# A change to a kernel

A Trainium2 kernel in raw Bass. Each change is traced through the code before it is run; then its result is given, and at the end why.

## The inputs

From the reference program:

~~~python
D_MODEL = 1024
BATCH = 1
SEQ = 1024
DEPTH = 2
DEC_BATCH = 1
DEC_SEQ = 32
PAST_LEN = 2048
CHUNK = 64
A_HEADS = 4
A_HEAD_DIM = 64
A_WIDTH = A_HEADS * A_HEAD_DIM
A_CHUNK = 128
B_HEADS = 8
B_KV_HEADS = 2
HEAD_DIM = 64
B_WIDTH = B_HEADS * HEAD_DIM
B_KV_WIDTH = B_KV_HEADS * HEAD_DIM
IDX_HEADS = 4
IDX_DIM = 64
TOPK_MAX = 256
Q_BLOCK = 128
ROPE_THETA = 10000.0
C_GROUPS = 4
C_WIDTH = 256
CONV_WIDTH = 31
MIX_WIDTH = A_WIDTH + B_WIDTH + C_WIDTH
D_FF = -(-(8 * D_MODEL) // (3 * 256)) * 256
N_MOD = 6
EPS = 1e-6
IN_SIZES = (2 * A_WIDTH, B_WIDTH, B_KV_WIDTH, B_KV_WIDTH, IDX_HEADS * IDX_DIM, IDX_DIM, IDX_HEADS, 2 * C_WIDTH)
N_IN = 2 * A_WIDTH + B_WIDTH + 2 * B_KV_WIDTH + IDX_HEADS * IDX_DIM + IDX_DIM + IDX_HEADS + 2 * C_WIDTH
kernel_name = 'hybrid_streaming_encoder_step'
_drawn_inputs = setup_inputs
def setup_inputs(seed: int = 0) -> dict:
    key = jax.random.key(seed)
    kk = jax.random.split(key, 26)
    nrm = lambda k, shape, s: jax.random.normal(k, shape, jnp.float32) * s
    return {
        'x_prompt': nrm(kk[0], (BATCH, SEQ, D_MODEL), 1.0),
        'x_sample': nrm(kk[1], (DEC_BATCH, DEC_SEQ, D_MODEL), 1.0),
        'cache_k': nrm(kk[2], (DEPTH, DEC_BATCH, PAST_LEN, B_KV_HEADS, HEAD_DIM), 1.0),
        'cache_v': nrm(kk[3], (DEPTH, DEC_BATCH, PAST_LEN, B_KV_HEADS, HEAD_DIM), 1.0),
        'cache_kidx': nrm(kk[4], (DEPTH, DEC_BATCH, PAST_LEN, IDX_DIM), 1.0),
        'state_conv': nrm(kk[5], (DEPTH, DEC_BATCH, CONV_WIDTH - 1, C_WIDTH), 0.5),
        'c_prompt': nrm(kk[6], (BATCH, D_MODEL), 1.0),
        'c_sample': nrm(kk[7], (DEC_BATCH, D_MODEL), 1.0),
        'w_ada': nrm(kk[8], (DEPTH, D_MODEL, N_MOD * D_MODEL), 0.5 * D_MODEL ** -0.5),
        'b_ada': nrm(kk[9], (DEPTH, N_MOD * D_MODEL), 0.01),
        'g_norm1': 1.0 + nrm(kk[10], (DEPTH, D_MODEL), 0.01),
        'g_norm2': 1.0 + nrm(kk[11], (DEPTH, D_MODEL), 0.01),
        'w_in': nrm(kk[12], (DEPTH, D_MODEL, N_IN), D_MODEL ** -0.5),
        'w_spatial': nrm(kk[13], (DEPTH, A_HEADS, A_CHUNK, A_CHUNK), A_CHUNK ** -0.5),
        'b_spatial': 1.0 + nrm(kk[14], (DEPTH, A_HEADS, A_CHUNK), 0.1),
        'w_dw': nrm(kk[15], (DEPTH, CONV_WIDTH, C_WIDTH), CONV_WIDTH ** -0.5),
        'b_dw': nrm(kk[16], (DEPTH, C_WIDTH), 0.01),
        'g_cnorm': 1.0 + nrm(kk[17], (DEPTH, C_WIDTH), 0.01),
        'w_out': nrm(kk[18], (DEPTH, MIX_WIDTH, D_MODEL), MIX_WIDTH ** -0.5),
        'w_gate': nrm(kk[19], (DEPTH, D_MODEL, D_FF), D_MODEL ** -0.5),
        'w_up': nrm(kk[20], (DEPTH, D_MODEL, D_FF), D_MODEL ** -0.5),
        'w_down': nrm(kk[21], (DEPTH, D_FF, D_MODEL), D_FF ** -0.5),
        'g_final': 1.0 + nrm(kk[22], (D_MODEL,), 0.01),
    }
def setup_inputs(seed=0):
    import zlib
    import numpy as np
    out = dict(_drawn_inputs(seed))
    spreads = {}
    factors = {'b_ada': 3.325,
     'g_norm1': 4.915,
     'g_norm2': 8.0,
     'b_spatial': 3.802,
     'b_dw': 8.0,
     'g_cnorm': 8.0,
     'g_final': 5.646}
    for name, (base, spread) in spreads.items():
        noise = np.random.default_rng([zlib.crc32(name.encode()), seed]).standard_normal(out[name].shape)
        drawn = base * np.exp(spread * noise) if base else spread * noise
        out[name] = __import__('jax').numpy.asarray(drawn.astype(out[name].dtype))
    for name, factor in factors.items():
        out[name] = (out[name] * factor).astype(out[name].dtype)
    return out
~~~

## The kernel

This version passes the check below. Parts that the changes do not touch are left out, as marked.

~~~python
from contextlib import ExitStack
import numpy as np
import concourse.bass as bass
from concourse import mybir
ALU = mybir.AluOpType
ACT = mybir.ActivationFunctionType
AX = mybir.AxisListType
F32 = mybir.dt.float32
F32R = mybir.dt.float32r
BF16 = mybir.dt.bfloat16
U32 = mybir.dt.uint32
P = 128
D = 1024
KD = D // P
SEQ, DEC, PAST = 1024, 32, 2048
TOK = SEQ + DEC
NT, TW = 3, TOK // 3
DEPTH = 2
HD = 64
QB = SEQ // P
FF = 22
GROUPS = (6, 5, 6, 5)
# ... lines 23 to 25 left out
CB = 32
# ... lines 27 to 34 left out
SC_AT = [sum(WIDTHS[:n]) for n in range(len(WIDTHS) + 1)]
# ... lines 36 to 54 left out
SAMPLE_CHUNKS = [(c, min(512, SAMPLE_KEYS - c)) for c in range(0, SAMPLE_KEYS, 512)]
# ... lines 56 to 60 left out
OUT_STRIPS = 8
ROTATED = [S_KIW, S_QI0, S_QI1, S_K, S_Q0, S_Q1, S_Q2, S_Q3]
COPIED = [S_CA0, S_CG0, S_CA1, S_CG1, S_AV0, S_AV1, S_AU0, S_AU1, S_V]
FIRST_OUT = IN_STRIPS
FIRST_FF = FIRST_OUT + OUT_STRIPS
STRIPS = FIRST_FF + 2 * FF + len(GROUPS) * KD
# ... lines 67 to 71 left out
LN_EXP = "natural_log_exp_and_others"
# ... lines 73 to 75 left out
C_ID, C_ONES, C_MEAN, C_WK, C_GF, C_NSD = 0, P, 2 * P, 3 * P, 3 * P + 4 * NSRCH, 3 * P + 4 * NSRCH + 8
C_COLS = C_NSD + P
TILE = TOK * 4
ADA_PE, ADA_DVE = 5, 7
ZB = 4352
class Signal:
    def __init__(self, sem, per_layer, first=0):
        self.sem, self.per_layer, self.first = sem, per_layer, first
    def at(self, l, n):
        assert not isinstance(n, int) or isinstance(l, int) or n + self.first > 0
        return l * self.per_layer + (n + self.first)
def build(nc, a, o):
    a, o = dict(a), dict(o)
    with ExitStack() as ctx:
        def signal(name, per_layer, first=0):
            return Signal(ctx.enter_context(nc.semaphore(name)), per_layer, first)
        base = nc.sbuf_base + (-nc.sbuf_base) % 64
        end = nc.sbuf_usable_end
        def place(name, off, shape, dt):
            size = int(np.prod(shape[1:])) * (2 if dt == BF16 else 4)
            assert base + off + size <= end, (name, base + off + size - end)
# ... lines 97 to 107 stand in the diff
        PT_O = W_O + (QB + 1) * 2 * P * 4
        vnat = place("vnat", PT_O, [P, QB + 1, P], F32)
        gv = place("gv", X_O, [P, 2, TOK], F32)
        gu = place("gu", X_O + 2 * TILE, [P, 2, TOK], F32)
        hp = place("hp", X_O + 4 * TILE, [P, 2, HPW], F32)
        cy = place("cy", X_O + 4 * TILE, [P, 2, TOK], F32)
        sg = place("sg", X_O + 4 * TILE + 2 * HPW * 4, [P, TOK], F32)
        wsp = place("wsp", X_O + 5 * TILE + 2 * HPW * 4, [P, 4, P], F32)
        assert X_O + 5 * TILE + 2 * HPW * 4 + 2048 <= H_O
        w_raw = place("w_raw", RING_O, [P, KD, P], F32)
        w_hi = [place(f"w_hi{s}", RING_O + 4096 * (1 + s), [P, KD, P], F32R) for s in range(2)]
        w_lo = [place(f"w_lo{s}", RING_O + 4096 * (3 + s), [P, KD, P], F32R) for s in range(2)]
        w_ada0 = [place(f"w_ada0_{s}", o, [P, 4, D], F32) for s, o in enumerate((H_O, H_O + 16384, R_O, R_O + 16384))]
        q = place("q", R_O, [P, 4, TOK], F32)
        k = place("k", R_O + 4 * TILE, [P, TOK], F32)
        vT = place("vT", R_O + 5 * TILE, [P, TOK], F32)
        hT = place("hT", R_O, [P, 2, HPB, CB], F32)
        CW_O = R_O + 2 * HPW * 4
        cw = [place(f"cw{s}", CW_O + s * 4096, [P, 8, P], F32) for s in range(CONV_SLOTS)]
        kic = place("kic", CW_O + 8192, [P, PAST], F32)
        assert CW_O + CONV_SLOTS * 4096 <= R_O + 6 * TILE
        qi = place("qi", R_O + 6 * TILE, [P, 2, TOK], F32)
        ki = place("ki", R_O + 8 * TILE, [P, TOK], F32)
        notsel = place("notsel", R_O + 6 * TILE, [P, SC_AT[-1]], BF16)
        SC_O = R_O + 9 * TILE
# ... lines 133 to 135 left out
        Z_O = SC_O + SC_AT[-1] * 4
        swapped = place("swapped", Z_O, [P, TOK], F32)
        wiT = place("wiT", Z_O + ZB, [P, TOK], F32)
        co = place("co", Z_O + ZB, [P, SEQ // CB + 1, CB], F32)
        st_tmp = place("st_tmp", Z_O + ZB, [P, TOK], F32)
        rank = place("rank", Z_O, [P, SEQ], F32)
        rank_samp = place("rank_samp", SC_O, [P, SAMPLE_KEYS], F32)
        CS_O = Z_O + 2 * ZB
        cossin = place("cossin", CS_O, [P, 2, TOK], F32)
        negmax = place("negmax", CS_O, [P, 8, P], F32R)
        recip = place("recip", CS_O + 4096, [64, 2, 512], F32)
        cond_row = place("cond_row", Z_O, [P, 2, D], F32)
        w_ada = [place(f"w_ada{s}", CS_O + s * 4096, [P, D], F32) for s in range(2)]
# ... lines 149 to 154 stand in the diff
        m_hi = place("m_hi", R_O, [P, KD, TOK], F32R)
# ... lines 156 to 162 stand in the diff
            t = place(name, at[0], shape, dt)
            at[0] += int(np.prod(shape[1:])) * (2 if dt == BF16 else 4)
            at[0] += -at[0] % 32
            return t
        vec = small("vec", [P, V_COLS], F32)
        con = small("con", [P, C_COLS], F32)
        q_samp = small("q_samp", [P, 4 * DEC], F32)
        qi_samp = small("qi_samp", [P, 2 * DEC], F32)
        ones_r = small("ones_r", [P, P], F32R)
        neg_ident = small("neg_ident", [P, 4, P], BF16)
        neg_fold = small("neg_fold", [DEC, 4, DEC], BF16)
        notsel_diag = small("notsel_diag", [P, P], BF16)
        fold = small("fold", [P, DEC], F32)
        wsel = small("wsel", [P, DEC], F32)
        wcol = small("wcol", [P, 1], F32)
        wi = small("wi", [P, QB + 1, 4], F32)
        cond_in = small("cond_in", [P, KD, 2], F32)
        cond = small("cond", [P, KD, 2], F32)
        mod_raw = small("mod_raw", [P, 2, 48], F32)
# ... lines 182 to 187 stand in the diff
        relu = probs
        s_sgn = small("s_sgn", [P, NSRCH], F32)
        s_rank = small("s_rank", [P, NSRCH], F32)
        s_need = small("s_need", [P, NSRCH], F32)
        s_thr = small("s_thr", [P, NSRCH], U32)
        s_cand = small("s_cand", [P, NSRCH], U32)
        s_cnt = small("s_cnt", [P, NSRCH], F32)
        s_keep = small("s_keep", [P, NSRCH], U32)
        s_bit = small("s_bit", [P, 1], U32)
        s_tmp = small("s_tmp", [P, NSRCH], F32)
        ps = ctx.enter_context(nc.psum_tensor("ps", [P, 8, 512], F32))
        ident = con[:, C_ID:C_ID + P]
        ones = con[:, C_ONES:C_ONES + P]
        mean_w = con[:, C_MEAN:C_MEAN + P]
        def tiles3(bank):
            return ps[:, bank:bank + NT, 0:TW]
        def as3(ap):
            return ap.rearrange("p (a b) -> p a b", a=NT)
        def stat_parts(s):
            if s == ST_SAMPLED:
                return [(src[:, :, SEQ:TOK], st_tmp[:, at:at + 2 * DEC].rearrange("p (a b) -> p a b", a=2),
                         ps[:, 6, at:at + 2 * DEC].rearrange("p (a b) -> p a b", a=2)) for src, at in ((gv, 0), (cy, 2 * DEC))]
            src = gv[:, s - ST_GATE, 0:SEQ] if s < ST_SAMPLED else cy[:, s - ST_CONV, 0:SEQ]
            return [(src.rearrange("p (a b) -> p a b", a=2), st_tmp[:, 0:SEQ].rearrange("p (a b) -> p a b", a=2), ps[:, 6:8, :])]
# ... lines 212 to 223 left out
        row_loaded = signal("row_loaded", DMA, DMA)
# ... lines 225 to 227 left out
        mod_ready = signal("mod_ready", 1)
        sq_ready = signal("sq_ready", 2 * KD, KD)
        sq_taken = signal("sq_taken", 2 * KD, KD)
# ... lines 231 to 237 stand in the diff
        w_hi_ready = signal("w_hi_ready", STRIPS)
        w_ready = signal("w_ready", STRIPS, 1)
        w_used = signal("w_used", STRIPS, 2)
# ... lines 241 to 296 left out
        ss_ready = signal("ss_ready", N_SL)
        ss_taken = signal("ss_taken", N_SL)
        c_ready = signal("c_ready", 2)
# ... lines 300 to 307 stand in the diff
        carried = signal("carried", 0)
        y_stored = [signal(f"y_stored{s}", 0) for s in range(2)]
        block = ctx.enter_context(nc.Block())
        G_STRIP = [FIRST_FF + 2 * sum(GROUPS[:g]) + g * KD for g in range(len(GROUPS))]
        G_BLOCK = [sum(GROUPS[:g]) for g in range(len(GROUPS))]
        G_ADA = [2 * sum(GROUPS[:g]) + g for g in range(len(GROUPS))]
        assert G_ADA[-1] + 2 * GROUPS[-1] + 1 == 48
        DOTS = [(n, i, c, min(512, (i + 1) * P - c), hp) for n, i in enumerate(SEARCHED)
# ... lines 316 to 318 left out
        def settle(eng):
            eng.sem_inc(carried.sem, 1)
# ... lines 321 to 323 left out
        def _(sp):
# ... lines 325 to 334 left out
            for l in range(DEPTH):
                def load_strip(j, src, nk=KD):
                    sp.wait_ge(w_ready.sem, w_ready.at(l, j))
                    settle(sp)
                    sp.dma_start(w_raw[:, 0:nk, :], src).then_inc(w_loaded.sem, 16)
                def load_ada(m, slot):
                    sp.wait_ge(ada_used.sem, ada_used.at(l, m - 1))
                    settle(sp)
                    sp.dma_start(w_ada[slot][:], a["w_ada"][l, m]).then_inc(ada_loaded[slot].sem, 16)
                load_strip(0, a["w_in"][l, 0])
                sp.wait_ge(x_fed.sem, x_fed.at(l, 0))
# ... lines 346 to 355 left out
                for j in range(IN_STRIPS):
                    if j:
                        load_strip(j, a["w_in"][l, j])
                    if j == S_QI1:
                        sp.wait_ge(h_ready.sem, h_ready.at(l, KD))
# ... lines 361 to 378 left out
                    if j == 9:
                        sp.wait_ge(hp_ready.sem, hp_ready.at(l, 2))
                        settle(sp)
                        sp.dma_start(o["cp"][l], hp[:, :, HP0 + SEQ - CW + 1:HP0 + SEQ]).then_inc(conv_stored.sem, 16)
# ... lines 383 to 395 left out
                    if j == S_Q3:
                        sp.wait_ge(st_done.sem, st_done.at(l, ST_SAMPLED + 1))
                        settle(sp)
                        sp.dma_start(o["av"][l], gv[:, :, SEQ:TOK]).then_inc(av_stored.sem, 16)
# ... lines 400 to 414 left out
                for j in range(1, OUT_STRIPS):
                    load_strip(FIRST_OUT + j, a["w_out"][l, j])
                    if j == 1:
                        sp.wait_ge(c_ready.sem, c_ready.at(l, 2))
                        settle(sp)
                        for d in range(4, KD):
# ... lines 421 to 427 stand in the diff
                        for e in range(2):
                            load_strip(G_STRIP[g] + e, a["w_up"][l, G_BLOCK[g], e])
                    with sp.Fori(1, nf) as f:
                        for e in range(2):
                            load_strip(f * 2 + (G_STRIP[g] + e), a["w_up"][l, f + G_BLOCK[g], e])
                        for e in range(2):
                            load_ada(f * 2 + (G_ADA[g] + e - 2), (G_ADA[g] + e) % 2)
                    for d in range(2):
                        load_strip(G_STRIP[g] + 2 * nf + d, a["w_down"][l, d, :, G_BLOCK[g]:G_BLOCK[g] + nf], nf)
                    for e in range(2):
                        load_ada(G_ADA[g] + 2 * nf - 2 + e, (G_ADA[g] + e) % 2)
                    with sp.Fori(2, KD) as d:
                        load_strip(d + (G_STRIP[g] + 2 * nf), a["w_down"][l, d, :, G_BLOCK[g]:G_BLOCK[g] + nf], nf)
                    load_ada(G_ADA[g] + 2 * nf, G_ADA[g] % 2)
            for i in range(KD):
                sp.wait_ge(h_hi_ready.sem, h_hi_ready.at(DEPTH, i + 1))
# ... lines 444 to 446 left out
            for done in (ki_stored, kv_stored, av_stored, conv_stored):
                sp.wait_ge(done.sem, done.at(DEPTH, 0))
        @block.gpsimd
        def _(pool):
            for l in range(DEPTH):
                def split_lo(j, slot):
                    pool.wait_ge(w_hi_ready.sem, w_hi_ready.at(l, j + 1))
                    nc.gpsimd.tensor_tensor(w_lo[slot][:], w_raw[:], w_hi[slot][:].bitcast(F32), ALU.subtract)\
                        .then_inc(w_ready.sem, 1)
                def rotate(n):
# ... lines 457 to 460 left out
                    nc.gpsimd.tensor_tensor(swapped[0:rows, :], swapped[0:rows, :], cossin[0:rows, 1, :], ALU.mult).then_inc(z_sin.sem, 1)
                    pool.wait_ge(z_sin.sem, z_sin.at(l, n + 1))
                    nc.gpsimd.tensor_tensor(dst, dst, swapped[0:rows, :], ALU.add).then_inc((idx_rot if n < 3 else kv_rot).sem, 1)
                split_lo(0, 0)
                split_lo(1, 1)
                pool.wait_ge(h_ready.sem, h_ready.at(l, KD))
# ... lines 467 to 469 left out
                nc.gpsimd.memset(hp[:, :, HP0 + SEQ:HPS - CW + 1], 0.0).then_inc(hp_edges.sem, 1)
                for j in range(2, IN_STRIPS):
# ... lines 472 to 479 left out
                    if j - 2 in (S_CG0, S_CG1):
                        m = (S_CG0, S_CG1).index(j - 2)
                        pool.wait_ge(z_act.sem, z_act.at(l, COPIED.index(j - 2) + 1))
                        for dst, t0, n in ((HP0, 0, SEQ), (HPS, SEQ, DEC)):
                            last = nc.gpsimd.tensor_tensor(hp[:, m, dst:dst + n], hp[:, m, dst:dst + n], sg[:, t0:t0 + n], ALU.mult)
# ... lines 485 to 488 left out
                pool.wait_ge(w_used.sem, w_used.at(l, IN_STRIPS))
                nc.gpsimd.memset(vaug[:, :, :, HD:P], 1.0).then_inc(vaug_ones.sem, 1)
                split_lo(FIRST_OUT + 1, 1)
                with pool.Fori(0, (STRIPS - FIRST_OUT - 2) // 2) as n:
                    for e in range(2):
                        split_lo(n * 2 + (FIRST_OUT + 2 + e), e)
        @block.scalar
        def _(act):
            def power(dst, src, exponent, bias, scale, view=lambda v: v):
# ... lines 498 to 514 stand in the diff
                        nc.scalar.mul(hf[kk % 2][:], xn[kk % 2][:], con[:, C_GF + kk:C_GF + kk + 1])\
# ... lines 516 to 527 stand in the diff
                act.wait_ge(w_loaded.sem, w_loaded.at(l, (j + 1) * 16))
                if isinstance(j, int) and j == FIRST_OUT:
                    act.wait_ge(w_used.sem, w_used.at(l, j))
                else:
                    act.wait_ge(w_used.sem, w_used.at(l, j - 1))
                nc.scalar.copy(w_hi[slot][:], w_raw[:]).then_inc(w_hi_ready.sem, 1)
            def square_fed(l, kk, n, e):
                act.wait_ge(x_fed.sem, x_fed.at(l, n))
                act.wait_ge(sq_taken.sem, sq_taken.at(l, kk + (KD - 1)))
                square(kk, e)
            act.wait_ge(const_loaded.sem, 32)
            nc.scalar.activation(cond[:], cond_in[:], ACT.Silu).then_inc(cond_ready.sem, 1)
            for n in range(ADA_PE):
# ... lines 541 to 544 left out
                if n == 1:
                    act.wait_ge(consts_made.sem, 1)
                    act.wait_ge(x_loaded.sem, 16)
                    for kk in range(KD):
                        if kk >= 2:
                            act.wait_ge(sq_taken.sem, kk - 1)
                        square(kk, kk % 2)
                    act.wait_ge(row_loaded.sem, 16)
# ... lines 553 to 559 stand in the diff
                    act.wait_ge(dots_ready.sem, dots_ready.at(l, n + 1))
                    if 2 <= n < N_DOTS + 2:
                        act.wait_ge(relu_taken.sem, relu_taken.at(l, n - 1))
                    nc.scalar.activation(relu[n % 2][:, 0:heads, 0:w], ps[:, 6:6 + heads, 0:w], ACT.Relu).then_inc(relu_ready.sem, 1)
                def count(step, scores):
                    act.wait_ge(cand_ready.sem, cand_ready.at(l, step + 1))
                    for n in scores:
                        rows = P if n < PSRCH else DEC
                        last = nc.scalar.activation(notsel[0:rows, SC_AT[n]:SC_AT[n + 1]],
                                                    score[0:rows, SC_AT[n]:SC_AT[n + 1]], ACT.Sign, scale=-1.0,
                                                    bias=s_cand[0:rows, n:n + 1].bitcast(F32),
                                                    accum_out=s_cnt[0:rows, n:n + 1])
                    last.then_inc(counted.sem, 1)
                def square_centred(s):
# ... lines 574 to 576 left out
                    for src, tmp, _ in stat_parts(s):
                        last = nc.scalar.activation(tmp, src, ACT.Square)
# ... lines 579 to 588 left out
                for j in range(IN_STRIPS):
                    bank = strip_bank(j)
                    if j == S_KIW:
                        act.wait_ge(w_used.sem, w_used.at(l, j + 1))
                        nc.scalar.copy(as3(wiT[64:68, :]), ps[64:68, bank:bank + NT, 0:TW]).then_inc(wi_rows.sem, 1)
                    if j in COPIED:
                        act.wait_ge(w_used.sem, w_used.at(l, j + 1))
                        if j in (S_CA0, S_CA1):
# ... lines 597 to 601 left out
                            nc.scalar.copy(hp[:, m, HPS:HPW], ps[:, bank + 2, SEQ - 2 * TW:TW]).then_inc(z_act.sem, 1)
                        elif j in (S_CG0, S_CG1):
                            if j == S_CG1:
                                act.wait_ge(hp_ready.sem, hp_ready.at(l, 1))
                            nc.scalar.activation(as3(sg[:]), tiles3(bank), ACT.Sigmoid).then_inc(z_act.sem, 1)
                        elif j == S_V:
                            nc.scalar.copy(as3(vT[:]), tiles3(bank)).then_inc(z_act.sem, 1)
                        else:
                            dst = {S_AV0: gv[:, 0, :], S_AV1: gv[:, 1, :], S_AU0: gu[:, 0, :], S_AU1: gu[:, 1, :]}[j]
                            nc.scalar.activation(as3(dst), tiles3(bank), ACT.Gelu).then_inc(z_act.sem, 1)
# ... lines 612 to 631 left out
                for m in range(2):
# ... lines 633 to 636 left out
                    nc.scalar.copy(vnat[0:DEC, QB, :], ps[0:DEC, 5, 0:P]).then_inc(vn_ready.sem, 1)
# ... lines 638 to 668 left out
                for t, (c, w) in enumerate(SAMPLE_CHUNKS):
# ... lines 670 to 675 left out
                for kk in range(KD):
                    if kk == KD - 4:
                        for m in range(2):
                            act.wait_ge(st_done.sem, st_done.at(l, ST_CONV + m + 1))
                            nc.scalar.activation(mix[:, 6 + m, :], cy[:, m, :], ACT.Silu,
                                                 scale=vec[:, V_GCN + m:V_GCN + m + 1]).then_inc(c_ready.sem, 1)
                    if kk == KD - 2:
                        act.drain()
                    nc.scalar.copy(m_hi[:, kk, :], mix[:, kk, :]).then_inc(m_hi_ready.sem, 1)
                with act.Fori(0, KD // 2) as d:
                    for e in range(2):
# ... lines 687 to 702 stand in the diff
                        nc.scalar.copy(a_hi[:, f, :], act_f[:]).then_inc(a_hi_ready.sem, 1)
                        split_hi(l, j + 3, 1)
                    last_group = g == len(GROUPS) - 1
                    with act.Fori(0, KD // 2 - (1 if last_group else 0)) as d:
                        for e in range(2):
                            split_hi(l, d * 2 + (G_STRIP[g] + 2 * nf + 2 + e), e)
                            if last_group:
                                square_fed(l, d * 2 + e, d * 2 + (KD * g + e + 1), e)
# ... lines 711 to 717 stand in the diff
                pe.wait_ge(sumsq_ready.sem, sumsq_ready.at(l, which + 1))
                for t in range(NT):
# ... lines 720 to 734 stand in the diff
                    if beside is not None:
                        beside(kk)
            pe.wait_ge(const_loaded.sem, 32)
# ... lines 738 to 746 left out
            for l in range(DEPTH):
                rms(l, 0)
# ... lines 749 to 812 left out
                for j in range(IN_STRIPS):
# ... lines 814 to 824 left out
                    def beside(kk):
# ... lines 826 to 852 left out
                for m in range(2):
# ... lines 854 to 860 left out
                    nc.tensor.transpose(ps[0:DEC, 5, 0:P], gv[:, m, SEQ:TOK], ident).then_inc(vn_turned.sem, 1)
# ... lines 862 to 871 left out
                nc.tensor.transpose(ps[0:DEC, 5, 0:P], vT[:, SEQ:TOK], ident).then_inc(v_turned.sem, 1)
# ... lines 873 to 882 left out
                def pair_free(unit):
                    if unit in IN_PLACE_BEFORE:
                        kind, n = IN_PLACE_BEFORE[unit]
                        taken = s_taken if kind == "L" else p_ready
                        pe.wait_ge(taken.sem, taken.at(l, n + 1))
# ... lines 888 to 952 left out
                def sst(t):
                    c0, w = SAMPLE_CHUNKS[t]
# ... lines 955 to 978 left out
                def spv(t):
                    c0, w = SAMPLE_CHUNKS[t]
# ... lines 981 to 984 left out
                    for kb in range(w // rows):
                        for n in range(2):
                            vals = vcache[:, c0 // P + kb, n, :] if c0 < PAST else vaug[0:DEC, QB, n, :]
                            last = nc.tensor.matmul(ps[:, 3 + n, 0:P], vals, probs[(N_S + t) % 2][0:rows, n, kb * P:(kb + 1) * P],
                                                    start=(c0 + kb == 0), stop=(c0 >= PAST))
# ... lines 990 to 996 left out
                for j in range(2):
                    strip(l, FIRST_OUT + j, j, 3 * j, KD, m_hi, m_lo, (m_ready, 0) if j == 0 else None)
                with pe.Fori(1, KD // 2) as d:
# ... lines 1000 to 1013 stand in the diff
                            strip(l, d * 2 + (G_STRIP[g] + 2 * nf + e), e, 3 * e, nf, a_hi, a_lo,
                                  (a_ready, G_BLOCK[g]) if e == 0 else None)
# ... lines 1016 to 1039 stand in the diff
                    last = nc.vector.scalar_tensor_tensor(out=junk[:] if c == 0 else w, in0=w, scalar=1.0,
                                                          in1=cond_row[:, c, :], op0=ALU.mult, op1=ALU.mult,
                                                          accum_out=mod_raw[:, c, bass.ds(m, 1)])
                return last
            def next_layer(l, f, c):
                slot = c % 2
                dve.wait_ge(ada_loaded[slot].sem, ada_loaded[slot].at(l, (f + (c // 2 + 1)) * 16))
                modulate(w_ada[slot][:], f * 2 + c).then_inc(ada_used.sem, 1)
                dve.drain()
            def modulation(l):
                dve.wait_ge(vec_loaded.sem, vec_loaded.at(l, 16))
                b_ada = vec[:, V_BADA:V_BADA + 48].rearrange("p (s k) -> p s k", s=6)
                for c in range(2):
                    nc.vector.tensor_tensor(mod[:, :, :, c], mod_raw[:, c, :].rearrange("p (s k) -> p s k", s=6), b_ada,
                                            ALU.add)
                dve.drain()
                for which, g0 in enumerate((V_G1, V_G2)):
                    for c in range(2):
                        last = nc.vector.scalar_tensor_tensor(out=gain[:, which, :, c], in0=mod[:, 3 * which + 1, :, c],
# ... lines 1059 to 1065 stand in the diff
            nc.vector.memset(s_cnt[:], 0.0)
            nc.vector.memset(w_raw[:], 0.0)
            nc.vector.tensor_copy(ones_r[:], ones)
            for b in range(4):
                nc.vector.tensor_scalar(neg_ident[:, b, :], ident, -BIG, None, ALU.mult)
                nc.vector.tensor_scalar(neg_fold[:, b, :], ident[0:DEC, 0:DEC], -BIG, None, ALU.mult)
                nc.vector.tensor_copy(fold[DEC * b:DEC * (b + 1), :], ident[DEC * b:DEC * (b + 1), DEC * b:DEC * (b + 1)])
            nc.vector.tensor_copy(notsel_diag[:], con[:, C_NSD:C_NSD + P])
            dve.drain()
            dve.sem_inc(consts_made.sem, 1)
            dve.wait_ge(x_loaded.sem, 16)
            nc.vector.memset(sumsq[:], 0.0)
            dve.drain()
            for kk in range(KD):
                add_square(kk + 1, kk % 2)
# ... lines 1081 to 1090 left out
            nc.vector.tensor_copy(mod_raw[:, :, 0:4 * ADA_PE],
                                  ps[:, 7, 0:8 * ADA_PE].rearrange("p (m c) -> p c m", c=2)).then_inc(ada_used.sem, 2)
            dve.drain()
# ... lines 1094 to 1100 stand in the diff
                    if before is not None:
                        dve.wait_ge(before[0].sem, before[0].at(l, before[1]))
                    nc.vector.stream_shuffle(as3(swapped[0:rows, :]), z, swap_pairs).then_inc(z_rot.sem, 1)
                def count(out_col, n, scalar, compare):
                    rows = P if n < NSRCH - 1 else DEC
                    nc.vector.tensor_scalar(notsel[0:rows, SC_AT[n]:SC_AT[n + 1]], score[0:rows, SC_AT[n]:SC_AT[n + 1]],
                                            scalar, None, compare, ALU.add, accum_out=out_col[0:rows, n:n + 1])
                def start_search(n0, n1):
# ... lines 1109 to 1113 left out
                    nc.vector.tensor_scalar(s_sgn[:, n0:n1], s_tmp[:, n0:n1], 2.0, -1.0, ALU.mult, ALU.add)
                    for need, c in ((s_rank, C_WK), (s_need, C_WK + 2 * NSRCH)):
                        nc.vector.tensor_tensor(need[:, n0:n1], s_tmp[:, n0:n1], con[:, c + n0:c + n1], ALU.mult)
                    dve.drain()
                    for need, c in ((s_rank, C_WK + NSRCH), (s_need, C_WK + 3 * NSRCH)):
                        nc.vector.tensor_tensor(need[:, n0:n1], need[:, n0:n1], con[:, c + n0:c + n1], ALU.add)
# ... lines 1120 to 1192 left out
                def scale(s):
# ... lines 1194 to 1201 left out
                def take_conv(group):
# ... lines 1203 to 1205 left out
                    bias = vec[:, V_BDW + CB * m + c:V_BDW + CB * m + c + 8].unsqueeze(2)
# ... lines 1207 to 1209 left out
                    nc.vector.tensor_tensor(co[:, n:n + 1, c:c + 8].rearrange("p b c -> p c b"), made[:, :, n + 1:n + 2],
                                            bias, ALU.add).then_inc(conv_taken.sem, 1)
# ... lines 1212 to 1220 left out
                for j in range(IN_STRIPS):
                    bank = strip_bank(j)
                    if j in ROTATED:
                        dve.drain()
                        dve.wait_ge(w_used.sem, w_used.at(l, j + 1))
# ... lines 1226 to 1233 left out
                    if j == S_QI1:
# ... lines 1235 to 1243 left out
                        nc.vector.tensor_scalar(wsel[:], fold[:], wcol[:, 0:1], None, ALU.mult).then_inc(wi_ready.sem, 1)
# ... lines 1245 to 1266 left out
                    if j + 1 == SAMPLE_IN:
                        for c, (c0, w) in enumerate(samp_chunks):
                            dve.wait_ge(samp_sum.sem, samp_sum.at(l, c + 1))
                            s0 = SC_AT[NSRCH - 1] + c0
                            nc.vector.tensor_copy(score[0:DEC, s0:s0 + w], ps[0:DEC, 7, 0:w]).then_inc(samp_taken.sem, 1)
# ... lines 1272 to 1293 left out
                for m in range(2):
                    dve.wait_ge(sp_ready.sem, sp_ready.at(l, m + 1))
                    for e in range(2):
                        r = slice(64 * e, 64 * e + 64)
                        bias = vec[r, V_BS + P * m:V_BS + P * (m + 1)]
# ... lines 1299 to 1305 left out
                    nc.vector.tensor_tensor(mix[:, m, :], mix[:, m, :], gu[:, m, :], ALU.mult).then_inc(gated.sem, 1)
# ... lines 1307 to 1380 left out
                output(QB, 3, DEC, SEQ, TOK)
                for kk in range(KD):
                    dve.wait_ge(m_hi_ready.sem, m_hi_ready.at(l, kk + 1))
                    nc.vector.tensor_tensor(m_lo[:, kk, :], mix[:, kk, :], m_hi[:, kk, :].bitcast(F32), ALU.subtract)\
                        .then_inc(m_ready.sem, 1)
                def add_gated(which, d, bank, done):
                    for c, dst, src in (
                            (0, x[:, d, 0:2 * TW].rearrange("p (a b) -> p a b", a=2), ps[:, bank:bank + 2, 0:TW]),
                            (0, x[:, d, 2 * TW:SEQ], ps[:, bank + 2, 0:SEQ - 2 * TW]),
                            (1, x[:, d, SEQ:TOK], ps[:, bank + 2, SEQ - 2 * TW:TW])):
                        last = nc.vector.scalar_tensor_tensor(out=dst, in0=src, scalar=mod[:, which, d, c:c + 1],
                                                              in1=dst, op0=ALU.mult, op1=ALU.add)
                    last.then_inc(done.sem, 1)
# ... lines 1394 to 1412 stand in the diff
                        dve.drain()
                        if g == 0:
                            dve.wait_ge(row_ready.sem, row_ready.at(l, 1))
                        for e in range(2):
                            next_layer(l, f, G_ADA[g] + e)
                    if g == len(GROUPS) - 1:
                        nc.vector.memset(sumsq[:], 0.0)
                        dve.drain()
                    with dve.Fori(0, KD // 2) as d:
                        for e in range(2):
                            dve.wait_ge(w_used.sem, w_used.at(l, d * 2 + (G_STRIP[g] + 2 * nf + e + 1)))
                            add_gated(5, d * 2 + e, 3 * e, x_fed)
# ... lines 1425 to 1431 stand in the diff
def _rotary():
    half = HD // 2
    inv = np.power(np.float64(10000.0), (np.float32(-2.0) * np.arange(half, dtype=np.float32) / np.float32(HD))
                   .astype(np.float64)).astype(np.float32)
    pos = np.concatenate([np.arange(SEQ), PAST + np.arange(DEC)]).astype(np.float32)
# ... lines 1437 to 1519 left out
    kk = got["k"].reshape(DEPTH, 2, HD, TOK)[:, :, back].transpose(0, 3, 1, 2)
# ... lines 1521 to 1527 left out
~~~

## The check

Each version is built for the chip and then run in the instruction-level simulator with its race detector on. The run must end, and the outputs must be finite and agree with the reference within bounds. A version can fail by a data race, a semaphore race, a deadlock, NaN or inf, wrong values, a read of memory that it has not written, or a refusal by the build. The simulator fills memory that was never written with NaN and refuses most reads of bytes that still belong to an earlier tile.

## Change 1, to the kernel above

~~~diff
--- before.py
+++ after.py
@@ -97,11 +97,13 @@
             return nc.alloc_sbuf_tensor_at(name, shape, dt, offset=base + off)
         X_O = 0
         H_O = X_O + KD * TILE
-        RING_O = H_O + 2 * KD * TILE
+        RING_O = H_O + 2 * KD * (TILE + 8)
         R_O = RING_O + 5 * 4096
         x = place("x", X_O, [P, KD, TOK], F32)
         h_hi = place("h_hi", H_O, [P, KD, TOK], F32R)
         h_lo = place("h_lo", H_O + KD * TILE, [P, KD, TOK], F32R)
+        u_hi = place("u_hi", H_O, [P, KD, TOK + 2], F32R)
+        u_lo = place("u_lo", H_O + KD * (TILE + 8), [P, KD, TOK + 2], F32R)
         mix = place("mix", H_O, [P, KD, TOK], F32)
         W_O = H_O + KD * TILE
         vaug = place("vaug", W_O, [P, QB + 1, 2, P], F32)
@@ -149,6 +151,8 @@
         junk = place("junk", Z_O - 4 * D, [P, D], F32)
         sq = [place(f"sq{s}", H_O + (KD + 5 + s) * TILE, [P, TOK], F32) for s in range(2)]
         sumsq = place("sumsq", H_O + (KD + 7) * TILE, [P, TOK], F32)
+        sq2 = [place("sq2_0", Z_O + ZB, [P, TOK], F32), place("sq2_1", CS_O, [P, TOK], F32)]
+        sumsq2 = place("sumsq2", CS_O + TILE, [P, TOK], F32)
         rstd = place("rstd", R_O + 3 * TILE, [P, TOK], F32)
         xn = [place(f"xn{s}", R_O + (4 + s) * TILE, [P, TOK], F32) for s in range(2)]
         hf = [place(f"hf{s}", R_O + (6 + s) * TILE, [P, TOK], F32) for s in range(2)]
@@ -156,7 +160,7 @@
         m_lo = place("m_lo", R_O + KD * TILE, [P, KD, TOK], F32R)
         a_hi = place("a_hi", R_O, [P, GROUPS[0], TOK], F32R)
         a_lo = place("a_lo", R_O + GROUPS[0] * TILE, [P, GROUPS[0], TOK], F32R)
-        silu = place("silu", R_O + 2 * GROUPS[0] * TILE, [P, TOK], F32)
+        gate_f = place("gate_f", R_O + 2 * GROUPS[0] * TILE, [P, TOK], F32)
         act_f = place("act_f", R_O + (2 * GROUPS[0] + 1) * TILE, [P, TOK], F32)
         at = [CS_O + 2 * TILE]
         def small(name, shape, dt):
@@ -182,6 +186,9 @@
         mod = small("mod", [P, 6, KD, 2], F32)
         gain = small("gain", [P, 2, KD, 2], F32)
         eps = small("eps", [P, 1], F32)
+        gate_b = small("gate_b", [P, 2], F32)
+        up_b = small("up_b", [P, 2], F32)
+        rstd2 = small("rstd2", [P, TOK], F32)
         smax2 = small("smax2", [P, 2, 2, 8], F32)
         smax_s = small("smax_s", [P, 2, N_SL + 1], F32)
         probs = [small(f"probs{s}", [P, 2, 512], F32) for s in range(2)]
@@ -231,7 +238,7 @@
         sumsq_ready = signal("sumsq_ready", 2)
         rms_summed = signal("rms_summed", 2)
         rstd_ready = signal("rstd_ready", 2)
-        xn_ready = signal("xn_ready", 2 * KD)
+        xn_ready = signal("xn_ready", KD)
         h_hi_ready = signal("h_hi_ready", 2 * KD)
         h_ready = signal("h_ready", 2 * KD)
         w_loaded = signal("w_loaded", STRIPS * DMA)
@@ -300,8 +307,10 @@
         m_hi_ready = signal("m_hi_ready", KD)
         m_ready = signal("m_ready", KD)
         x_mixed = signal("x_mixed", KD)
-        silu_ready = signal("silu_ready", FF, 1)
-        act_ready = signal("act_ready", FF, 1)
+        gate_scaled = signal("gate_scaled", FF, 1)
+        up_scaled = signal("up_scaled", FF, 1)
+        silu_ready = signal("silu_ready", FF)
+        act_ready = signal("act_ready", FF)
         a_hi_ready = signal("a_hi_ready", FF)
         a_ready = signal("a_ready", FF)
         x_fed = signal("x_fed", len(GROUPS) * KD, 1)
@@ -421,7 +430,7 @@
                             bring_back(d)
                 for e in range(2):
                     load_strip(FIRST_FF + e, a["w_up"][l, 0, e])
-                sp.wait_ge(w_used.sem, w_used.at(l, FIRST_FF))
+                sp.wait_ge(rstd_ready.sem, rstd_ready.at(l, 2))
                 sp.dma_start(cond_row[:], a["cond_row"]).then_inc(row_loaded.sem, 16)
                 for g, nf in enumerate(GROUPS):
                     if g:
@@ -498,17 +507,16 @@
                 nc.scalar.activation(view(dst), src, ACT.Ln, bias=bias, scale=scale)
                 act.drain()
                 return nc.scalar.activation(dst, dst, ACT.Exp, scale=exponent)
-            def square(kk, e):
-                nc.scalar.activation(sq[e][:], x[:, kk, :], ACT.Square).then_inc(sq_ready.sem, 1)
-            def norm(l, which, final=False):
-                c0 = KD * which
-                if which == 0 and not final:
+            def square(kk, e, into=sq):
+                nc.scalar.activation(into[e][:], x[:, kk, :], ACT.Square).then_inc(sq_ready.sem, 1)
+            def norm(l, final=False):
+                if not final:
                     split_hi(l, 0, 0)
                 nc.scalar.preload_act_table_set(LN_EXP)
-                act.wait_ge(rms_summed.sem, rms_summed.at(l, which + 1))
+                act.wait_ge(rms_summed.sem, rms_summed.at(l, 1))
                 power(rstd[:], tiles3(3), -0.5, eps[:, 0:1], 1.0 / D, as3).then_inc(rstd_ready.sem, 1)
                 for kk in range(KD):
-                    act.wait_ge(xn_ready.sem, xn_ready.at(l, c0 + kk + 1))
+                    act.wait_ge(xn_ready.sem, xn_ready.at(l, kk + 1))
                     if final:
                         if kk >= 2:
                             act.wait_ge(y_stored[kk % 2].sem, 16 * (kk // 2))
@@ -516,12 +524,12 @@
                             .then_inc(h_hi_ready.sem, 1)
                         continue
                     if kk >= 2:
-                        act.wait_ge(h_ready.sem, h_ready.at(l, c0 + kk - 1))
-                    if kk == 0 and which == 0:
+                        act.wait_ge(h_ready.sem, h_ready.at(l, kk - 1))
+                    if kk == 0:
                         act.wait_ge(mod_ready.sem, mod_ready.at(l, 1))
                     for c, (t0, t1) in enumerate(((0, SEQ), (SEQ, TOK))):
                         nc.scalar.activation(hf[kk % 2][:, t0:t1], xn[kk % 2][:, t0:t1], ACT.Identity,
-                                             bias=mod[:, 3 * which, kk, c:c + 1], scale=gain[:, which, kk, c:c + 1])
+                                             bias=mod[:, 0, kk, c:c + 1], scale=gain[:, 0, kk, c:c + 1])
                     act.drain()
                     nc.scalar.copy(h_hi[:, kk, :], hf[kk % 2][:]).then_inc(h_hi_ready.sem, 1)
             def split_hi(l, j, slot):
@@ -553,7 +561,7 @@
                     nc.scalar.activation(cond_row[:], cond_row[:], ACT.Silu).then_inc(row_ready.sem, 1)
             for l in range(DEPTH):
                 act.wait_ge(x_fed.sem, x_fed.at(l, 0))
-                norm(l, 0)
+                norm(l)
                 split_hi(l, 1, 1)
                 n_dots = 0
                 def relu_step(n, heads, w):
@@ -687,16 +695,27 @@
                         split_hi(l, d * 2 + (FIRST_OUT + 2 + e), e)
                         act.wait_ge(x_mixed.sem, x_mixed.at(l, d * 2 + (e + 1)))
                         act.wait_ge(sq_taken.sem, sq_taken.at(l, d * 2 + (e - 1)))
-                        square(d * 2 + e, e)
-                norm(l, 1)
+                        square(d * 2 + e, e, sq2)
+                        for c, (t0, t1) in enumerate(((0, SEQ), (SEQ, TOK))):
+                            last = nc.scalar.activation(u_hi[:, d * 2 + e, t0:t1], x[:, d * 2 + e, t0:t1], ACT.Copy,
+                                                        scale=gain[:, 1, d * 2 + e, c:c + 1])
+                        last.then_inc(h_hi_ready.sem, 1)
+                nc.scalar.preload_act_table_set(LN_EXP)
+                act.wait_ge(rms_summed.sem, rms_summed.at(l, 2))
+                nc.scalar.activation(rstd2[:, SEQ:TOK], ps[:, 5, 0:DEC], ACT.Ln, bias=eps[:, 0:1], scale=1.0 / D)
+                nc.scalar.activation(rstd2[:, 0:SEQ].rearrange("p (a b) -> p a b", a=2), ps[:, 6:8, :], ACT.Ln,
+                                     bias=eps[:, 0:1], scale=1.0 / D)
+                act.drain()
+                nc.scalar.activation(rstd2[:], rstd2[:], ACT.Exp, scale=-0.5).then_inc(rstd_ready.sem, 1)
                 act.wait_ge(row_loaded.sem, row_loaded.at(l, 16))
                 nc.scalar.activation(cond_row[:], cond_row[:], ACT.Silu).then_inc(row_ready.sem, 1)
                 for g, nf in enumerate(GROUPS):
                     with act.Fori(0, nf) as f:
                         j = f * 2 + G_STRIP[g]
-                        act.wait_ge(w_used.sem, w_used.at(l, j + 1))
-                        act.wait_ge(act_ready.sem, act_ready.at(l, f + G_BLOCK[g]))
-                        nc.scalar.activation(as3(silu[:]), tiles3(0), ACT.Silu).then_inc(silu_ready.sem, 1)
+                        act.wait_ge(gate_scaled.sem, gate_scaled.at(l, f + (G_BLOCK[g] + 1)))
+                        for c, (t0, t1) in enumerate(((0, SEQ), (SEQ, TOK))):
+                            last = nc.scalar.activation(gate_f[:, t0:t1], gate_f[:, t0:t1], ACT.Silu, bias=gate_b[:, c:c + 1])
+                        last.then_inc(silu_ready.sem, 1)
                         split_hi(l, j + 2, 0)
                         act.wait_ge(act_ready.sem, act_ready.at(l, f + (G_BLOCK[g] + 1)))
                         act.wait_ge(x_fed.sem, x_fed.at(l, KD * g))
@@ -711,7 +730,7 @@
                 for e in range(2):
                     square_fed(l, KD - 2 + e, KD * (len(GROUPS) - 1) + KD - 1 + e, e)
             act.wait_ge(x_fed.sem, x_fed.at(DEPTH, 0))
-            norm(DEPTH, 0, final=True)
+            norm(DEPTH, final=True)
         @block.tensor
         def _(pe):
             def rms(l, which):
@@ -720,15 +739,16 @@
                     last = nc.tensor.matmul(ps[:, 3 + t, 0:TW], ones, sumsq[:, t * TW:(t + 1) * TW],
                                             start=True, stop=True)
                 last.then_inc(rms_summed.sem, 1)
-            def strip(l, j, slot, bank, nk, hi, lo, k_ready=None, beside=None):
+            def strip(l, j, slot, bank, nk, hi, lo, k_ready=None, beside=None, more=0):
                 pe.wait_ge(w_ready.sem, w_ready.at(l, j + 1))
                 for kk in range(nk):
                     if k_ready is not None:
                         pe.wait_ge(k_ready[0].sem, k_ready[0].at(l, k_ready[1] + kk + 1))
                     for p, (wt, mv) in enumerate(((w_hi, hi), (w_hi, lo), (w_lo, hi))):
                         for t in range(NT):
-                            last = nc.tensor.matmul(ps[:, bank + t, 0:TW], wt[slot][:, kk, :],
-                                                    mv[:, kk, t * TW:(t + 1) * TW],
+                            w = TW + more if t == NT - 1 else TW
+                            last = nc.tensor.matmul(ps[:, bank + t, 0:w], wt[slot][:, kk, :],
+                                                    mv[:, kk, t * TW:t * TW + w],
                                                     start=(kk == 0 and p == 0), stop=(kk == nk - 1 and p == 2))
                     if kk == nk - 1:
                         last.then_inc(w_used.sem, 1)
@@ -1000,14 +1020,22 @@
                     for e in range(2):
                         pe.wait_ge(x_mixed.sem, x_mixed.at(l, d * 2 + (e - 1)))
                         strip(l, d * 2 + (FIRST_OUT + e), e, 3 * e, KD, m_hi, m_lo)
-                rms(l, 1)
+                def rms2(kk):
+                    if kk == KD - 2:
+                        pe.wait_ge(sumsq_ready.sem, sumsq_ready.at(l, 2))
+                        for bank, t0, t1 in ((5, SEQ, TOK), (6, 0, SEQ // 2), (7, SEQ // 2, SEQ)):
+                            last = nc.tensor.matmul(ps[:, bank, 0:t1 - t0], ones, sumsq2[:, t0:t1], start=True, stop=True)
+                        last.then_inc(rms_summed.sem, 1)
+                pe.wait_ge(x_mixed.sem, x_mixed.at(l, KD - 1))
+                strip(l, FIRST_FF, 0, 0, KD, u_hi, u_lo, (h_ready, KD), rms2, 2)
+                pe.wait_ge(rstd_ready.sem, rstd_ready.at(l, 2))
+                strip(l, FIRST_FF + 1, 1, 3, KD, u_hi, u_lo, None, None, 2)
                 for g, nf in enumerate(GROUPS):
-                    with pe.Fori(0, nf) as f:
-                        for e, taken in enumerate((silu_ready, act_ready)):
+                    with pe.Fori(1 if g == 0 else 0, nf) as f:
+                        for e, taken in enumerate((gate_scaled, up_scaled)):
                             pe.wait_ge(x_fed.sem, x_fed.at(l, KD * g))
                             pe.wait_ge(taken.sem, taken.at(l, f + G_BLOCK[g]))
-                            strip(l, f * 2 + (G_STRIP[g] + e), e, 3 * e, KD, h_hi, h_lo,
-                                  (h_ready, KD) if (g, e) == (0, 0) else None)
+                            strip(l, f * 2 + (G_STRIP[g] + e), e, 3 * e, KD, u_hi, u_lo, None, None, 2)
                     with pe.Fori(0, KD // 2) as d:
                         for e in range(2):
                             pe.wait_ge(x_fed.sem, x_fed.at(l, d * 2 + (KD * g + e - 1)))
@@ -1016,24 +1044,23 @@
             rms(DEPTH, 0)
         @block.vector
         def _(dve):
-            def norm(l, which, final=False):
-                c0 = KD * which
+            def norm(l, final=False):
                 dve.sem_inc(sumsq_ready.sem, 1)
-                if which == 0 and not final:
+                if not final:
                     modulation(l)
-                dve.wait_ge(rstd_ready.sem, rstd_ready.at(l, which + 1))
+                dve.wait_ge(rstd_ready.sem, rstd_ready.at(l, 1))
                 for kk in range(KD + 1):
                     if kk < KD:
                         if kk >= 2:
-                            dve.wait_ge(h_hi_ready.sem, h_hi_ready.at(l, c0 + kk - 1))
+                            dve.wait_ge(h_hi_ready.sem, h_hi_ready.at(l, kk - 1))
                         nc.vector.tensor_tensor(xn[kk % 2][:], x[:, kk, :], rstd[:], ALU.mult).then_inc(xn_ready.sem, 1)
                     if kk >= 1 and not final:
-                        dve.wait_ge(h_hi_ready.sem, h_hi_ready.at(l, c0 + kk))
+                        dve.wait_ge(h_hi_ready.sem, h_hi_ready.at(l, kk))
                         nc.vector.tensor_tensor(h_lo[:, kk - 1, :], hf[(kk - 1) % 2][:], h_hi[:, kk - 1, :].bitcast(F32),
                                                 ALU.subtract).then_inc(h_ready.sem, 1)
-            def add_square(value, e):
+            def add_square(value, e, total=sumsq, of=sq):
                 dve.wait_ge(sq_ready.sem, value)
-                nc.vector.tensor_tensor(sumsq[:], sumsq[:], sq[e][:], ALU.add).then_inc(sq_taken.sem, 1)
+                nc.vector.tensor_tensor(total[:], total[:], of[e][:], ALU.add).then_inc(sq_taken.sem, 1)
                 dve.drain()
             def modulate(w, m):
                 for c in range(2):
@@ -1059,7 +1086,7 @@
                                                               scalar=1.0, in1=vec[:, g0:g0 + KD], op0=ALU.add, op1=ALU.mult)
                 last.then_inc(mod_ready.sem, 1)
             dve.wait_ge(const_loaded.sem, 32)
-            for passed in (x_fed, w_ready, w_used, w_used, silu_ready, act_ready):
+            for passed in (x_fed, w_ready, w_used, w_used, gate_scaled, up_scaled):
                 dve.sem_inc(passed.sem, 1)
             nc.vector.memset(eps[:], EPS)
             nc.vector.memset(score[:], 0.0)
@@ -1094,7 +1121,7 @@
             cos = cossin[:, 0, :]
             swap_pairs = [i ^ 1 for i in range(32)]
             for l in range(DEPTH):
-                norm(l, 0)
+                norm(l)
                 def rotate(bank, rows, dst, before):
                     z = ps[0:rows, bank:bank + NT, 0:TW]
                     nc.vector.tensor_tensor(as3(dst), z, as3(cos[0:rows, :]), ALU.mult)
@@ -1394,19 +1421,38 @@
                 for half in x_back:
                     dve.wait_ge(half.sem, half.at(l, 4 * 16))
                 settle(dve)
-                nc.vector.memset(sumsq[:], 0.0)
                 dve.drain()
+                nc.vector.tensor_copy(u_hi[:, :, TOK:TOK + 2], mod[:, 3, :, :])
+                nc.vector.memset(sumsq2[:], 0.0)
+                dve.drain()
+                nc.vector.tensor_tensor(u_lo[:, :, TOK:TOK + 2], mod[:, 3, :, :], u_hi[:, :, TOK:TOK + 2].bitcast(F32), ALU.subtract)
                 with dve.Fori(0, KD // 2) as d:
                     for e in range(2):
                         dve.wait_ge(w_used.sem, w_used.at(l, d * 2 + (FIRST_OUT + e + 1)))
                         add_gated(2, d * 2 + e, 3 * e, x_mixed)
-                        add_square(sq_ready.at(l, d * 2 + (e + 1)), e)
-                norm(l, 1)
+                        add_square(sq_ready.at(l, d * 2 + (e + 1)), e, sumsq2, sq2)
+                        dve.wait_ge(h_hi_ready.sem, h_hi_ready.at(l, d * 2 + (KD + e + 1)))
+                        for c, (t0, t1) in enumerate(((0, SEQ), (SEQ, TOK))):
+                            last = nc.vector.scalar_tensor_tensor(
+                                out=u_lo[:, d * 2 + e, t0:t1], in0=x[:, d * 2 + e, t0:t1], scalar=gain[:, 1, d * 2 + e, c:c + 1],
+                                in1=u_hi[:, d * 2 + e, t0:t1].bitcast(F32), op0=ALU.mult, op1=ALU.subtract)
+                        last.then_inc(h_ready.sem, 1)
+                dve.sem_inc(sumsq_ready.sem, 1)
+                dve.wait_ge(rstd_ready.sem, rstd_ready.at(l, 2))
                 for g, nf in enumerate(GROUPS):
                     with dve.Fori(0, nf) as f:
+                        dve.wait_ge(w_used.sem, w_used.at(l, f * 2 + (G_STRIP[g] + 1)))
+                        nc.vector.tensor_copy(gate_b[:], ps[:, 2, TW:TW + 2])
+                        nc.vector.tensor_tensor(as3(gate_f[:]), as3(rstd2[:]), tiles3(0), ALU.mult).then_inc(gate_scaled.sem, 1)
                         dve.wait_ge(w_used.sem, w_used.at(l, f * 2 + (G_STRIP[g] + 2)))
+                        nc.vector.tensor_copy(up_b[:], ps[:, 5, TW:TW + 2])
+                        nc.vector.tensor_tensor(as3(act_f[:]), as3(rstd2[:]), tiles3(3), ALU.mult).then_inc(up_scaled.sem, 1)
+                        dve.drain()
                         dve.wait_ge(silu_ready.sem, silu_ready.at(l, f + (G_BLOCK[g] + 1)))
-                        nc.vector.tensor_tensor(as3(act_f[:]), as3(silu[:]), tiles3(3), ALU.mult).then_inc(act_ready.sem, 1)
+                        for c, (t0, t1) in enumerate(((0, SEQ), (SEQ, TOK))):
+                            last = nc.vector.scalar_tensor_tensor(out=act_f[:, t0:t1], in0=act_f[:, t0:t1], scalar=up_b[:, c:c + 1],
+                                                                  in1=gate_f[:, t0:t1], op0=ALU.add, op1=ALU.mult)
+                        last.then_inc(act_ready.sem, 1)
                         dve.wait_ge(a_hi_ready.sem, a_hi_ready.at(l, f + (G_BLOCK[g] + 1)))
                         nc.vector.tensor_tensor(a_lo[:, f, :], act_f[:], a_hi[:, f, :].bitcast(F32), ALU.subtract)\
                             .then_inc(a_ready.sem, 1)
@@ -1425,7 +1471,7 @@
                             if g == len(GROUPS) - 1:
                                 add_square(sq_ready.at(l, d * 2 + (KD + e + 1)), e)
                     next_layer(l, nf, G_ADA[g])
-            norm(DEPTH, 0, final=True)
+            norm(DEPTH, final=True)
 def _tokens(prompt, sample):
     both = np.concatenate([np.asarray(prompt)[0], np.asarray(sample)[0]], 0)
     return np.ascontiguousarray(both.T.reshape(-1, P, TOK).transpose(1, 0, 2))
~~~

### Trace

1. Hunks in order.
- Layout: `RING_O` grows by 128 B; `u_hi`/`u_lo` use a 4232 B row (1058 columns) from `H_O`.
- `sq2`, `sumsq2` at `Z_O + ZB`, `CS_O`, `CS_O + TILE`; `silu` becomes `gate_f`.
- Smalls: `gate_b`, `up_b`, `rstd2`.
- Signals: `xn_ready` KD per layer; `gate_scaled`/`up_scaled` start at 1; `silu_ready`/`act_ready` lose their offset.
- SP: the `cond_row` load waits `rstd_ready` 2.
- ACT: `norm` serves the first and the final norm only; `u_hi` and the squares are made inside the out-projection loop; `rstd2` from banks 5 to 7; Silu in place.
- PE: `strip` gains `more`; `rms2` rides in strip FIRST_FF.
- DVE: shift columns, `u_lo`, scaling, bias.

2. Offsets. TILE = 4224, H_O = 33792, RING_O = 33792 + 16·4232 = 101504, R_O = 121984, SC_O = R_O + 9·4224 = 160000. If SC_AT[-1] is 6304 (searched blocks 384 to 1024 plus 2080), Z_O = 185216. `m_lo` ends at R_O + 16·4224 = 189568 = Z_O + 4352, exactly where `sq2_0` begins. So squares written while PE still reads `m_lo` do not touch it. `sq2_1` is CS_O..+4224, `sumsq2` ends at CS_O + 2·TILE, where the smalls start.

3. Space. Does the growth fit? Added: 128 + 32 + 32 + 4224 = 4416 B. The smalls start at 202368; with an estimated `V_COLS` they come to about 21 KB, ending near 223.4 KB, against 229376 B of active partition. The old kernel then ended near 219.0 KB and passed. `nc.sbuf_usable_end`, `V_COLS` and `nc.sbuf_base` are not printed, so a small doubt stays, but nothing printed shows an overflow.

4. `u_hi` over `mix`, `u_lo` over `vaug` and the W area. DVE writes the columns TOK..TOK+2 after it has waited `m_hi_ready` for all kk and issued the `m_lo` subtracts, then `dve.drain()`. ACT's reads of `mix` are therefore done. ACT's first `u_hi` write follows `x_mixed` 1, which DVE raises after those subtracts. `vaug` was consumed by PE before `output(...)` on DVE. Some users of the W area are in left-out lines; no printed line reads it later.

5. Are the copied shift columns read too early? `tensor_copy(u_hi[..TOK..])`, memset, `dve.drain()`, then the `u_lo` subtract: the read-after-write is drained. Shapes [P, 8, 2] match `mod[:, 3, :, :]`. PE sees them through `h_ready`, raised later by DVE.

6. Out-projection loop, n = 0, 1, middle, 7. ACT: split strip FIRST_OUT+2+n needs strip FIRST_OUT+n used, then `x_mixed` n+1, then `sq_taken` 16l + 8 + n−1, so `sq2[e]` is reused only after square n−2 was added. DVE: `add_gated`, `sq_ready`, add, drain, `h_hi_ready` KD+n+1, `u_lo`. At n = 7 ACT needs the last out strip used; PE needs `x_mixed` 6 for it, which comes from DVE n = 5, fed by ACT n ≤ 5. There is no cycle. `u_lo` subtracts the rounded copy of the same product x·gain, so hi + lo restores it.

7. `rms2`. PE waits `x_mixed` 7 before writing banks 0 to 2, freeing strip 6's banks. After kk = 6 it waits `sumsq_ready` 2l+2, which follows all eight adds and the DVE read of bank 5 for d = 7. It then writes banks 5, 6, 7 with widths 32, 512, 512. ACT reads those banks after `rms_summed` 2l+2 while PE writes only banks 0 to 2. Strip FIRST_FF+1 (banks 3 to 5) waits `rstd_ready` 2l+2. No bank is shared. The Trainium skill's PSUM page says a `first_mm` clears bits only in its own bank, so the open sums in banks 0 to 2 survive.

8. Can SP starve PE? Strips FIRST_FF and FIRST_FF+1 are loaded before SP waits `rstd_ready`; `rms2` needs no later strip. That chain moves. `cond_row` (Z_O..+8192) overlaps `sq2_0` and the `m_lo` tail, and `w_ada` overlaps `sq2_1` and `sumsq2`; all are loaded after `rstd_ready`, hence after PE's read of `sumsq2`.

9. Widened strips. t = 2 reads `mv[:, kk, 704:1058]`, inside 1058, and writes 354 columns, below 512. Columns 352 and 353 of banks 2 and 5 hold W·shift for the two conditions, which DVE copies to `gate_b` and `up_b`. The algebra rstd·(W·(gain·x)) + W·shift matches the former norm, since all-ones stationary weights put the token sum on every partition.

10. FF loop, f = 0 of g = 0. PE has both strips done outside the loop, and `Fori(1, nf)` skips them. DVE raises `gate_scaled` to 2, ACT waits `at(0, 1)` = 2. Silu raises `silu_ready` to 1, DVE waits 1; `act_ready` 1 matches ACT's 1. For f = 1 PE waits `gate_scaled.at(l, 1)` = 2, so bank 0 was read; the `gate_b` copy is earlier on the in-order DVE queue. For l = 1 the offset is 22 for each, consistent. The final trip behaves alike.

11. Hazards in that loop. `act_f` and `up_b` are drained before the combined op. `gate_f` and `gate_b` are rewritten for f+1 only after DVE waited `silu_ready` f, and a `dve.drain()` stands between DVE's own read of `gate_f` and that rewrite. `act_f` is rewritten after `a_hi_ready`.

12. The removed wait of ACT on `w_used`: does the first down strip overwrite bank 0 before the last gate is read? Its kk = 0 wait covers only the first a block. Its weights, however, come from `split_hi(l, j + 2, 0)`, issued after the last Silu's `gate_scaled` wait; thus `w_ready` implies the scaling is done. The second down strip's split follows the last `act_ready`.

13. `gate_f` and `act_f` lie over `m_lo` tiles 12 and 13. DVE writes them after `w_used` of FIRST_FF, and the TensorE page has matmuls complete in program order, so the out strips are finished.

14. Late reuse: `sq` and `sumsq` lie over `u_lo`. The memset in the last group follows DVE's wait on the last up strip, and `square_fed` follows `x_fed`. Next-layer `h_hi` uses `rstd_ready` 3 and `xn_ready` 9 to 16, the final norm `rstd_ready` 5 and `xn_ready` 17 to 24, which the counts supply.

15. Operand rules. ACT Copy with a [P, 1] scale and Silu with a [P, 1] bias are plain ACTIVATE operands; every DVE op takes at most one PSUM input.

16. Forecast: no printed line gives a failure. The riskiest new access is `rms2` writing bank 5, closed by `sumsq_ready.at(l, 2)` together with PE's `rstd_ready` wait; the remaining doubt is the space total.

Verdict before the run: it passes the check (chance of passing: 82 in 100).

### Result

The version passed the check. It also gave the right result on a Trainium2 chip.

## Why change 1 passed

A near version failed with a data race:

~~~text
RaceCondition: Single-core race (core 0)
WRITE(cond_row_96) without proper synchronization with prior op READ(sq2_0_103) which is DVE instruction #796, but this WRITE is only synchronized with DVE instructions through #789. The current op is SDMA packets on HWDGE queue of SP (qSPDynamicHW) engines 0,1,2,3,4,5,6,7,8,9,10,11,12,13,14,15 (#79 on engine 0).
Prior Instruction I-13338 : DVE TensorTensor wait:S[sq_ready]>=R[DVE_tmp_13335] out=[dt.float32@sumsq2_105_set:[[1056, 128], [1, 1056]]] in=[dt.float32@sumsq2_105_set:[[1056, 128], [1, 1056]], dt.float32@sq2_0_103_set:[[1056, 128], [1, 1056]]] op=AluOpType.add  update:S[sq_taken]++1
[cut]
~~~

From that version to this one:

~~~diff
--- before.py
+++ after.py
@@ -431,5 +431,5 @@
                 for e in range(2):
                     load_strip(FIRST_FF + e, a["w_up"][l, 0, e])
-                sp.wait_ge(w_used.sem, w_used.at(l, FIRST_FF))
+                sp.wait_ge(rstd_ready.sem, rstd_ready.at(l, 2))
                 sp.dma_start(cond_row[:], a["cond_row"]).then_inc(row_loaded.sem, 16)
                 for g, nf in enumerate(GROUPS):
~~~

The place most likely to break is the `cond_row` load. The buffer `cond_row` occupies 8192 bytes from `Z_O`; `sq2[0]` starts at `Z_O + ZB`, 4352 bytes in, so a load issued too early overwrites live squares.

In the near version SP waited only for `w_used.at(l, FIRST_FF)`, the last out-projection strip. PE starts that strip after `x_mixed` 6, so DVE is known only through the `add_gated` of n = 5 (n = `d * 2 + e`). The message says the same: DVE is covered through #789, while the add reading `sq2_0` is #796. If #789 is the last `add_gated` op of n = 5, the next seven are its add, two `u_lo` ops, three `add_gated` ops and the add of n = 6, which is #796 and the last use of `sq2[0]`.

This version waits for `rstd_ready.at(l, 2)`. ACT raises it after `rms_summed`, PE raises that after `sumsq_ready`, and DVE raises `sumsq_ready` after all eight adds, each followed by `dve.drain()`. So the load follows every use of `sq2[0]`.

In the kernel before the change `w_used` sufficed: the squares lay in `sq`, placed from `H_O`, and of these buffers only the `m_lo` tail, read by PE, lay under `cond_row`. The rule, from code and message: a DMA must be ordered after the last reader of the bytes it overwrites.

The trace in hindsight. The forecast was right. Step 8 decided it: it names the overlap with `sq2_0` and the `rstd_ready` wait. It speaks of "PE's read of `sumsq2`"; the reader that matters is DVE's add, ordered by step 7's `sumsq_ready`. Step 16 calls bank 5 the riskiest access, but the near run failed at `cond_row`.

Step 13 is false: "`m_lo` tiles 12 and 13". `m_lo` starts at R_O + 8·TILE and has eight tiles, so these are its tiles 4 and 5; the ordering still holds.

Steps 2 and 3 rest on guesses, 6304 columns and about 21 KB of smalls. Step 3 compares with 229376 B and omits the 16 KiB descriptor scratch the SBUF page subtracts; the usable end is not printed. Against the page's 208 KiB (212992 B) the estimated end of 223.4 KB would not fit, so the estimate or that limit does not hold here. The pass settles that it fits.

To carry over. When a buffer moves under the target of a later DMA, recheck that the DMA's wait follows the last reader on every engine, since a wait on one engine's progress may cover another only up to an earlier loop trip.
